# A change to a kernel

A Trainium2 kernel in Tile. Each change is traced through the code before it is run; then its result is given, and at the end why.

## The inputs

From the reference program:

~~~python
D_MODEL = 1024
BATCH = 1
SEQ = 512
DEPTH = 1
CHUNK = 64
Q_BLOCK = 128
MEM_LEN = 256
MIX_WIDTH = D_MODEL
FOX_WIDTH = MIX_WIDTH // 2
FOX_HEAD_DIM = 64
FOX_HEADS = FOX_WIDTH // FOX_HEAD_DIM
GLA_WIDTH = MIX_WIDTH - FOX_WIDTH
GLA_HEADS = 4
GLA_VALUE_DIM = GLA_WIDTH // GLA_HEADS
GLA_KEY_DIM = GLA_VALUE_DIM // 2
GLA_KEY_WIDTH = GLA_HEADS * GLA_KEY_DIM
GLA_GATE_RANK = 16
GLA_TAU = 16.0
XATTN_HEADS = 4
XATTN_HEAD_DIM = D_MODEL // XATTN_HEADS
D_FF = 4 * D_MODEL
EPS = 1e-6
IN_SIZES = (FOX_WIDTH, FOX_WIDTH, FOX_WIDTH, FOX_HEADS,
            GLA_KEY_WIDTH, GLA_KEY_WIDTH, GLA_WIDTH, GLA_GATE_RANK, GLA_WIDTH)
IN_WIDTH = sum(IN_SIZES)
HEAD_DIM = 64
DA_HEADS = 8
DA_V_DIM = 2 * HEAD_DIM
NSA_HEADS = 16
NSA_GROUPS = 2
NSA_HPG = NSA_HEADS // NSA_GROUPS
CMP_BLOCK = 32
CMP_STRIDE = 16
CMP_HIDDEN = 256
SLC_BLOCK = 64
SLC_TOPN = 16
WIN = 512
SLC_Q_BLOCK = 64
D_FF_2 = 2816
ROPE_THETA = 10000.0
NEG_INF = -1e30
FORCE_SCORE = 1e9
NSA_GATE_W = 3 * NSA_HEADS
def setup_inputs(seed=0):
    out = dict(first_inputs(seed))
    for name, value in second_inputs(seed + 1).items():
        if name != "x":
            out[name + "_2"] = value
    return out
def setup_inputs(seed=0):
    import zlib
    import numpy as np
    out = dict(_drawn_inputs(seed))
    spreads = {}
    factors = {'norm_mix_g': 2.891,
     'fox_b_f': 3.05,
     'fox_q_norm_g': 8.0,
     'fox_k_norm_g': 8.0,
     'gla_b_gate': 8.0,
     'gla_out_norm_g': 6.88,
     'norm_xattn_g': 8.0,
     'norm_mem_g': 8.0,
     'xattn_q_norm_g': 8.0,
     'xattn_k_norm_g': 8.0,
     'norm_mlp_g': 3.374,
     'ffn1_norm_2': 4.391,
     'mix_norm_2': 3.837,
     'da_head_norm_2': 35.056,
     'cmp_pos_2': 24.956,
     'ffn2_norm_2': 13.514}
    for name, (base, spread) in spreads.items():
        noise = np.random.default_rng([zlib.crc32(name.encode()), seed]).standard_normal(out[name].shape)
        drawn = base * np.exp(spread * noise) if base else spread * noise
        out[name] = __import__('jax').numpy.asarray(drawn.astype(out[name].dtype))
    for name, factor in factors.items():
        out[name] = (out[name] * factor).astype(out[name].dtype)
    return out
~~~

## The kernel

This version passes the check below. Parts that the changes do not touch are left out, as marked.

~~~python
from contextlib import ExitStack
import numpy as np
import concourse.bass as bass
import concourse.bacc as bacc
import concourse.tile as tile
from concourse import mybir
from concourse.bass_utils import run_bass_kernel_spmd
F32 = mybir.dt.float32
F32R = mybir.dt.float32r
BF16 = mybir.dt.bfloat16
I32 = mybir.dt.int32
AF = mybir.ActivationFunctionType
OP = mybir.AluOpType
AX = mybir.AxisListType
S = 512
D = 1024
ML = 256
EPS = 1e-6
FF2 = 2816
NEG = -1e30
GCOLS = {}
_c = 0
# ... lines 23 to 27 left out
NGC = _c
SMALLPAD = 16
# ... lines 30 to 33 left out
    wait = [None, None]
# ... lines 35 to 38 left out
        wait[i] = None
# ... lines 40 to 48 left out
LATER = "later"
def both(*gens):
    live = [[g, 1] for i, g in enumerate(gens) if g is not None]
    while live:
        for x in list(live):
            for _ in range(x[1]):
                try:
                    v = next(x[0])
                except StopIteration:
                    live.remove(x)
                    break
                if v is not LATER:
                    yield v
# ... lines 62 to 64 left out
    more = True
# ... lines 66 to 83 left out
def flush(g):
    for v in g:
        assert not callable(v) or v()
class Lines:
    def __init__(self, pool):
        self.pool = pool
    def tile(self, shape, dtype, name, **kw):
        step = 64 if dtype == BF16 else 32
        n = int(np.prod(shape[1:]))
        if n % step == 0:
            return self.pool.tile(shape, dtype, name=name, **kw)
        assert len(shape) == 2
        return self.pool.tile([shape[0], -(-n // step) * step], dtype, name=name, **kw)[:, :n]
class Net:
# ... lines 98 to 113 left out
    def ps(self, name="lin"):
        return self.psum[name].tile([128, 512], F32, name=name)
    def mm(self, out, lhsT, rhs, start, stop, **kw):
        self.nc.tensor.matmul(out, lhsT, rhs, start=start, stop=stop, **kw)
    def tt(self, out, in0, in1, op):
        self.nc.vector.tensor_tensor(out, in0, in1, op=op)
    def stt(self, out, in0, scalar, in1, op0, op1):
        self.nc.vector.scalar_tensor_tensor(out, in0, scalar, in1, op0=op0, op1=op1)
    def act(self, out, in_, func, **kw):
        self.nc.scalar.activation(out, in_, func, **kw)
    def lo(self, out, full, hi):
        self.tt(out, full, hi.bitcast(F32), OP.subtract)
    def T(self, tag, p=128, n=512):
        return self.tmp.tile([128, 512], F32, name="t" + tag, bufs=self.tb.get(tag, 2))[:p, :n]
    def R(self, n=512):
        return self.tmp.tile([128, 512], F32R, name="r", bufs=3)[:, :n]
    def split(self, src, pool, tag, n=512, hring=False, lring=False):
        hi = self.R(n) if hring else pool.tile([128, n], F32R, name=tag + "h")
        lo = self.R(n) if lring else pool.tile([128, n], F32R, name=tag + "l")
        self.act(hi, src, AF.Copy)
        self.lo(lo, src, hi)
        return hi, lo
    def gcol(self, name, i=0):
        return self.gc[:, GCOLS[name][0] + i:GCOLS[name][0] + i + 1]
    def wsub(self, ap, keep=None):
        _, kt, n = ap.shape
        raw = self.wraw.tile([128, 1024], F32, name="wraw")
# ... lines 141 to 143 left out
        for c in range(0, kt * n, step):
            m = min(step, kt * n - c)
            if keep:
                self.kept += 1
                t = keep.tile([128, 2, m], F32R, name=f"wk{self.kept}")
            else:
                t = self.wspl.tile([128, 2, 512], F32R, name="wspl")
# ... lines 151 to 157 left out
        ps = self.ps(bank)
# ... lines 159 to 173 left out
    def nat(self, w, X, ntok, evac, W=None):
        W = W or self.wsub(w[0]) + self.wsub(w[1])
# ... lines 176 to 187 left out
    def rsqrt(self, ps, m, d, eps=None):
        if m <= 8:
            v, r, t, o = (self.small.tile([128, 8], F32, name="rq" + x, bufs=2)[:, :m] for x in "vrto")
# ... lines 191 to 202 left out
    def token_rsqrt(self, sqs, n, d, sel):
        c = sel.shape[1]
        m = n // 128
        ps = self.ps("tr")
        for z, sq in enumerate(sqs):
            for i in range(m):
                self.mm(ps[:, i * c:(i + 1) * c], sq[:, i * 128:(i + 1) * 128], sel, z + i == 0,
                        z == len(sqs) - 1 and i == m - 1, skip_group_check=True)
        return self.rsqrt(ps[:, :m * c], m * c, d)
    def spread(self, r, n):
        ps = self.ps("tr")
        m = n // 128
        parts = self.small.tile([128, 2, 4], F32R, name="spr", bufs=2)
        self.act(parts[:, 0, :m], r, AF.Copy)
        self.lo(parts[:, 1, :m], r, parts[:, 0, :m])
        for i in range(m):
            for z in range(2):
                self.mm(ps[:, i * 128:(i + 1) * 128], parts[:, z, i:i + 1].to_broadcast([128, 128]), self.identr,
                        z == 0, z == 1)
        return ps[:, :n]
    def parts(self, h, g, k, n, pool):
        hi = pool.tile([128, n], F32R, name=f"x{k}h")
        lo = pool.tile([128, n], F32R, name=f"x{k}l")
        self.act(hi, h[k], AF.Copy, scale=self.gcol(g, k))
        self.stt(lo, h[k], self.gcol(g, k), hi.bitcast(F32), OP.mult, OP.subtract)
        return hi, lo
    def norm(self, h, g, n=S, pool=None, spool=None, X=None):
# ... lines 230 to 232 left out
        X = X or []
# ... lines 234 to 242 left out
        rb = spool.tile([128, n], F32, name="rstdb")
        self.act(rb, self.spread(rs, n), AF.Copy)
        rn = self.small.tile([128, n // 128], F32, name="rstdn", bufs=1) if spool is self.stat \
            else spool.tile([128, n // 128], F32, name="rstdn")
        self.nc.vector.tensor_copy(rn, rs)
        return X, rb, rn
    def out_proj(self, w, Y, scale=None, banks=("lin",)):
        for j in range(8):
            ps = yield from self.lin(w[j], Y, bank=banks[j % len(banks)])
            if scale is None:
                self.tt(self.h[j], ps, self.h[j], OP.add)
            else:
                self.stt(self.h[j], ps, scale, self.h[j], OP.mult, OP.add)
    def exps(self, ps, dst, rs):
        nm = self.small.tile([128, 1], F32, name="nm")
        self.nc.vector.tensor_reduce(nm, ps, axis=AX.X, op=OP.max, negate=True)
        self.act(dst, ps, AF.Exp, bias=nm, accum_out=rs)
    def softmax(self, ps, dst, factor=None):
        rs = self.small.tile([128, 1], F32, name="rs")
        self.exps(ps, dst, rs)
        ri = self.small.tile([128, 1], F32, name="ri")
        self.nc.vector.reciprocal(ri, rs)
        self.nc.gpsimd.tensor_scalar(dst, dst, ri, 1.0 if factor is None else factor, op0=OP.mult, op1=OP.mult)
    def causal(self, ps, qb):
        n = (qb + 1) * 128
        self.mm(ps[:, qb * 128:n], self.identb, self.maskb, False, True)
    @staticmethod
    def po(qb):
        return 128 * (qb * (qb + 1) // 2)
    def pt(self, P, kbs):
        ps = self.ps("tr")
        at, n = {}, 0
        for kb in kbs:
            at[kb] = n
            for qb in range(kb, 4):
                self.nc.tensor.transpose(ps[:, n:n + 128], P(qb, kb) if callable(P) else
                                         P[:, self.po(qb) + kb * 128:self.po(qb) + (kb + 1) * 128], self.ident)
                n += 128
        hi = self.ptp.tile([128, n], F32R, name=f"pth{kbs[0]}")
        lo = self.ptp.tile([128, n], F32R, name=f"ptl{kbs[0]}")
        self.act(hi, ps[:, :n], AF.Copy)
        self.lo(lo, ps[:, :n], hi)
        return at, (hi, lo), n // 128
# ... lines 286 to 302 left out
    def move(self, dst, src, q="lo"):
        self.q[q].dma_start(dst.bitcast(F32), src.bitcast(F32))
    def stacks(self, hi, lo, pool):
        U = pool.tile([128, 2, 512], F32R, name="qu")
        self.move(U[0:64, 0], hi[0:64], "hi")
        self.move(U[64:128, 0], lo[0:64])
        self.move(U[0:64, 1], lo[64:128])
        self.move(U[64:128, 1], hi[64:128], "hi")
        return U
    def dup(self, t, U, q="lo"):
        for j in range(2):
            for r in range(2):
                self.move(U[r * 64:(r + 1) * 64, j], t[j * 64:(j + 1) * 64], q)
        return U
    def fold(self, ps, dst):
        t = self.T("b", 64, 512)
        self.act(t, ps[64:128], AF.Copy)
        self.tt(dst, ps[0:64], t, OP.add)
    def head_tiles(self, w, X, rn, pool, gate, done, W=None):
        raw = pool.tile([128, 4, 256], F32, name="hraw", bufs=2)
        ss = self.small.tile([128, 16], F32, name="hss", bufs=2)
        def evac(i, ps):
            self.act(raw[:, i], ps, AF.Copy)
            sq = self.T("b")[:, :256]
            self.act(sq, ps, AF.Square)
            self.nc.vector.tensor_reduce(ss[:, 4 * i:4 * i + 4], sq.rearrange("p (h d) -> p h d", h=4),
                                         axis=AX.X, op=OP.add)
        yield from self.nat(w, X, 4, evac, W)
        yield LATER
# ... lines 332 to 340 left out
        for t in range(2):
            while not gate(t):
                yield lambda: gate(t)
            ps = self.ps("tr")
            for i in range(4):
                self.nc.tensor.transpose(ps[:, i * 128:(i + 1) * 128], raw[:, i, t * 128:(t + 1) * 128], self.ident)
            yield 4 * 109
            done(t, ps)
    def scaled_split(self, ps, gain, hi, lo):
        self.act(hi, ps, AF.Copy, scale=gain)
        self.stt(lo, ps, gain, hi.bitcast(F32), OP.mult, OP.subtract)
    def rope(self, src, dst):
        sw = self.T("b")
        for q in range(4):
            self.q["rope"].dma_start(sw[q * 32:(q + 1) * 32], src[(q ^ 1) * 32:(q ^ 1) * 32 + 32])
        self.tt(dst, src, self.cost, OP.mult)
        yield LATER
        self.nc.gpsimd.tensor_tensor(sw, sw, self.sint, op=OP.mult)
        self.tt(dst, dst, sw, OP.add)
    def nat_parts(self, ps, scale, hi, lo):
        self.act(hi, ps, AF.Copy, scale=scale)
        self.stt(lo, ps, scale, hi.bitcast(F32), OP.mult, OP.subtract)
    def run(self):
        tc, nc, a = self.tc, self.nc, self.a
        with ExitStack() as ctx:
            def pool(name, bufs, c=ctx, side=None):
                kw = {"side": side} if side else {}
                return Lines(c.enter_context(tc.tile_pool(name=name, bufs=bufs, **kw)))
            def psum(c, **kw):
                self.psum = {k: c.enter_context(tc.tile_pool(name="ps" + k, bufs=b, space=bass.MemoryType.PSUM))
                             for k, b in kw.items()}
            attn = dict(lin=3, s=2, tr=2, o=1)
            dense = dict(lin=6, tr=2)
            self.newpool = pool
            self.newpsum = psum
# ... lines 376 to 379 left out
            self.small = ctx.enter_context(tc.tile_pool(name="small", bufs=8))
            self.small.tile([128, SMALLPAD], F32, name="fill", bufs=1)
            self.stat = pool("stat", 1)
            self.spill = ctx.enter_context(tc.tile_pool(name="spill", bufs=1, space=bass.MemoryType.DRAM))
            hctx = ExitStack()
            ctx.enter_context(tc.tile_pool(name="top", bufs=1, side="right")).tile([128, 24], F32, name="top")
# ... lines 386 to 412 left out
    def stage(self, name):
        for k in range(8):
            self.dbg(f"h_{name}", self.h[k], k)
    def setup(self):
        nc, a = self.nc, self.a
        self.ones = self.const.tile([128, 128], F32, name="ones")
        nc.vector.memset(self.ones, 1.0)
        self.gc = self.const.tile([128, NGC + 11], F32, name="gc")
# ... lines 421 to 425 left out
        for k in range(8):
            if k == 1:
                self.miscw = self.wsub(a["t_misc"][0])
            t = self.hp.tile([128, S], F32, name=f"h{k}")
            nc.sync.dma_start(t, a["xT"][k])
            self.h.append(t)
        self.ident = self.const.tile([128, 128], F32, name="ident")
        nc.gpsimd.dma_start(self.ident, a["ident"])
        self.identr = self.const.tile([128, 128], F32R, name="identr")
        nc.gpsimd.tensor_copy(self.identr, self.ident)
        self.mhalf = self.const.tile([128, 32], F32, name="mhalf")
        nc.vector.memset(self.mhalf, -0.5)
    def warm(self, n):
        for _ in range(n):
            self.mm(self.ps("tr")[:, :128], self.ones, self.ones, True, True)
    def late_setup(self):
        nc, a = self.nc, self.a
        self.identb = self.const.tile([128, 128], BF16, name="identb")
        nc.gpsimd.tensor_copy(self.identb, self.ident)
        self.maskb = self.const.tile([128, 128], BF16, name="maskb")
        m = self.T("b")[:, :128]
# ... lines 447 to 453 left out
    def mixer(self):
# ... lines 455 to 457 left out
        X = [self.parts(self.h, "mix", k, S, self.xp) for k in range(8)]
# ... lines 459 to 468 left out
        Y = [None] * 8
# ... lines 470 to 476 left out
            def fill():
                yield from self.fox_in(X, rb, rn, p1, p2, y, gates, first, self.gla_proj(0, X, rb, rn, p0))
# ... lines 479 to 483 left out
            def fill():
                yield from self.gla_proj(1, X, rb, rn, p1)
                yield from self.gla_gate(X, rb, p1)
# ... lines 487 to 490 left out
        with ExitStack() as c:
            rp = self.newpool("memraw", 1, c)
            mem = []
            for k in range(8):
                t = rp.tile([128, ML], F32, name=f"mem{k}")
# ... lines 496 to 501 left out
    def rowsel(self, pool, **kw):
        sel = pool.tile([128, 8], F32R, name="sel", **kw)
        raw = self.wraw.tile([128, 1024], F32, name="wraw")[:, :8]
        self.nc.sync.dma_start(raw, self.a["foxsel"])
        self.act(sel, raw, AF.Copy)
        return sel
    def log_sigmoids(self, srcs):
# ... lines 509 to 514 left out
        for e, (src, bias, rows) in zip(es, srcs):
            m = self.T("b")[rows]
            self.act(e, e, AF.Ln, bias=1.0)
            self.nc.vector.tensor_scalar(m, src, bias, 0.0, op0=OP.add, op1=OP.min)
            self.tt(m, m, e, OP.subtract)
            yield m
    def fox_in(self, X, rb, rn, p1, p2, y, gate, first, other):
        nc, a = self.nc, self.a
        r8 = slice(0, 8)
        def gates():
            mt = p1.tile([64, 512], F32, name="misc")
            self.tt(mt, gate[:64], rb[:64], OP.mult)
            yield LATER
            g2 = self.tmp.tile([64, 256], F32, name="g2", bufs=1)
            nc.sync.dma_start(g2[32:64], a["gate2"])
            srcs = [(mt[0:8], self.gcol("bf")[0:8], r8)]
            for i in range(2):
                ps = self.ps("s")
                self.mm(ps, g2[32:64, i * 128:(i + 1) * 128], mt[32:64], True, True)
                srcs.append((ps, self.gcol("bgate", i), slice(0, 128)))
            ls = self.log_sigmoids(srcs)
            c = self.T("a")
            on = self.T("a", 8)
            nc.vector.memset(on, 1.0)
            nc.vector.tensor_tensor_scan(c[r8], on, next(ls), 0.0, op0=OP.mult, op1=OP.add)
            cm = p1.tile([128, 512], F32R, name="cm")
            nc.vector.memset(cm.bitcast(F32), 0.0)
            self.act(cm[0:8], c[r8], AF.Copy)
            self.lo(cm[32:40], c[r8], cm[0:8])
            self.foxc = (cm, self.rowsel(self.small, bufs=1))
# ... lines 545 to 547 left out
            for i in range(2):
                cs = y.tile([128, 512], F32, name=f"cs{i}")
                nc.vector.tensor_tensor_scan(cs, rs, next(ls), 0.0, op0=OP.mult, op1=OP.add)
                self.cs.append(cs)
            yield 2 * 858
        V = p1.tile([128, 4, 8, 2, 64], F32R, name="foxv")
        self.foxv = V
        K = {}
        def key(g):
            def done(t, ps):
                kh, kl = self.R(), self.R()
                self.scaled_split(ps, self.gcol("foxk"), kh, kl)
                K[2 * g + t] = [self.dup(z, p2.tile([128, 2, 512], F32R, name=n), q)
                                for z, n, q in ((kh, "kd", "hi"), (kl, "kl", "lo"))]
            yield from self.head_tiles(a["n_fqk"][2 + g], X, rn, p1, lambda t: self.foxs >= 2 * (2 * g + t) - 2, done,
                                       None if g else first)
        def query(g):
            def done(t, ps):
                qh, ql = self.R(), self.R()
                self.scaled_split(ps, self.gx[:, 0:1], qh, ql)
                self.foxp[2 * g + t] = (*K[2 * g + t], self.stacks(qh, ql, p2))
            yield from self.head_tiles(a["n_fqk"][g], X, rn, p1, lambda t: self.foxs >= 2 * (2 * g + t) - 2, done)
        def value(g):
            def evac(i, ps):
                p = ps.rearrange("p (h d) -> p h d", h=4)
                self.nat_parts(p, rn[:, i:i + 1], V[:, i, 4 * g:4 * g + 4, 0, :], V[:, i, 4 * g:4 * g + 4, 1, :])
            yield from self.nat(a["n_fv"][g], X, 4, evac)
            self.foxvok[g] = True
        yield from pipe([key(0), gates(), query(0), value(0), other, key(1), query(1), value(1)])
    def fox_scores(self, h, P):
# ... lines 578 to 581 left out
        KD, KL, U = self.foxp[t]
        cm, sel = self.foxc
        for qb in range(4):
            n = (qb + 1) * 128
            q = slice(qb * 128, n)
            ps = self.ps("s")
            self.mm(ps[:, :n], U[:, j, q], KD[:, j, :n], True, False)
# ... lines 589 to 593 left out
    def fox(self, Y, y, p2):
        yt = {}
        def tail(h, P):
            t, j = divmod(h, 2)
            while not self.foxvok[t // 2]:
                yield lambda: self.foxvok[t // 2]
            o = self.ps("o")
            yield from self.av(o, P, lambda kb: [(self.foxv[:, kb, h], 0), (self.foxv[:, kb, h], 1)], True, True)
            if j == 0:
                yt[t] = p2.tile([128, 512], F32, name="yt", bufs=1)
            self.fold(o, yt[t][64 * j:64 * j + 64])
            if j:
                self.dbg("fox", yt[t], t)
                Y[t] = self.split(yt[t], y, f"y{t}")
        prev = None
        for h in range(8):
            P = p2.tile([128, 1280], F32, name="P")
# ... lines 611 to 613 left out
    def gla_proj(self, i, X, rb, rn, p1):
# ... lines 615 to 617 left out
        ps = yield from self.lin(a["t_gqk"][i], X)
        q = p1.tile([128, 512], F32, name=f"gq{i}")
# ... lines 620 to 624 left out
        ps = yield from self.lin(a["t_gqk"][2 + i], X)
# ... lines 626 to 629 left out
        k2 = p1.tile([128, 512], F32, name=f"gk{i}")
        self.tt(k2, k, e, OP.mult)
        G["kd"][i] = k2
        dd = self.small.tile([128, 8], F32, name=f"gdc{i}", bufs=1)
# ... lines 634 to 638 left out
        self.tt(k, k, e, OP.mult)
        ps = self.ps("tr")
        for t in range(4):
            nc.tensor.transpose(ps[:, t * 128:(t + 1) * 128], k[:, t * 128:(t + 1) * 128], self.ident)
        yield 4 * 109
        kk = p1.tile([128, 4, 128], F32, name=f"gkn{i}")
        nc.vector.tensor_copy(kk, ps.rearrange("p (t c) -> p t c", t=4))
        G["kn"][i] = kk
        V = p1.tile([128, 4, 256], F32, name=f"glav{i}")
        def evac(z, ps):
            self.act(V[:, z], ps, AF.Copy, scale=rn[:, z:z + 1])
        yield from self.nat(a["n_gv"][i], X, 4, evac)
        G["v"][i] = V
    def gla_gate(self, X, rb, p1):
        a, G = self.a, self.G
        for h in range(4):
            ps = yield from self.lin(a["t_gr"][h], X)
            g = p1.tile([128, 512], F32, name=f"gr{h}")
            self.tt(g, ps, rb, OP.mult)
            self.act(g, g, AF.Silu)
            G["gr"][h] = g
    def gla(self, Y, y, p1, p2):
        nc, a = self.nc, self.a
        mk = p1.tile([128, 4, 128], I32, name="glamask")
        nc.sync.dma_start(mk, a["glamask"])
        G = self.G
        for i in range(2):
# ... lines 666 to 668 left out
            qz = p2.tile([128, 2, 512], F32, name="gqz")
            kz = p2.tile([128, 4, 2, 128], F32, name="gkz")
            for j in range(2):
                r, z = (slice(64 * x, 64 * x + 64) for x in (j, 1 - j))
                nc.gpsimd.memset(qz[z, j], 0.0)
                nc.gpsimd.tensor_copy(qz[r, j], qd[r])
                nc.gpsimd.memset(kz[z, :, j], 0.0)
                nc.gpsimd.tensor_copy(kz[r, :, j], kn[r])
            sp = p1.tile([128, 8, 128], F32, name=f"gsp{i}")
            nc.vector.memset(sp[:, 0], 0.0)
            A = []
            for j in range(2):
                ps = self.ps("s")
                for t in range(4):
                    s = slice(t * 128, (t + 1) * 128)
                    self.mm(ps[:, s], kd[:, s], qz[:, j, s], True, True)
                At = p2.tile([128, 4, 128], F32, name="gA")
# ... lines 686 to 689 left out
            for n in range(7):
                ds = self.ps("s")
                self.mm(ds[:, :256], kz[:, n // 2, n % 2], V[:, n // 2], True, True)
                for j in range(2):
                    r = slice(64 * j, 64 * j + 64)
                    self.stt(sp[r, n + 1], sp[r, n], dc[r, n:n + 1], ds[r, 128 * j:128 * j + 128], OP.mult, OP.add)
                yield 2 * 214
            for j in range(2):
                h = 2 * i + j
                o = self.ps("o")
                for t in range(4):
                    s = slice(t * 128, (t + 1) * 128)
                    self.mm(o[:, s], V[:, t, j * 128:(j + 1) * 128], A[j][:, t], t == 0, False, skip_group_check=True)
                    for n in (2 * t, 2 * t + 1):
                        if n:
                            cc = slice(n * 64, n * 64 + 64)
                            self.mm(o[:, cc], sp[:, n], qz[:, j, cc], False, n == 7, skip_group_check=True)
                    yield 3 * 214
                og = p2.tile([128, 512], F32, name="go")
# ... lines 709 to 720 left out
    def xattn(self):
# ... lines 722 to 726 left out
        KK, VV, Q = [None] * 4, [None] * 4, [None] * 4
        X, rb, _ = self.norm(self.h, "xat")
        Y = [None] * 8
        def norm256(ws, X, rb, n, gains, tag):
            qs, sqs = [], []
            for w in ws:
# ... lines 733 to 738 left out
                sqs.append(sq)
            nc.gpsimd.tensor_tensor(sqs[0], sqs[0], sqs[1], op=OP.add)
            sqs = sqs[:1]
            yield LATER
# ... lines 743 to 752 left out
        def key(h):
            KK[h] = yield from norm256([a["t_xk"][2 * h + i] for i in range(2)], M, mrb, ML,
                                       [self.gcol("xk", i) for i in range(2)], "k")
        def value(h):
            V = p2.tile([128, 2, 2, 256], F32R, name="xv")
            def evac(i, ps):
                self.nat_parts(ps, mrn[:, i:i + 1], V[:, i, 0], V[:, i, 1])
            yield from self.nat(a["n_xv"][h], M, 2, evac)
            VV[h] = V
        def query(h):
            Q[h] = yield from norm256([a["t_xq"][2 * h + i] for i in range(2)], X, rb, S,
                                      [self.gx[:, 1 + i:2 + i] for i in range(2)], "q")
        def proj():
            yield from pipe([f(h) for h in range(4) for f in (key, value, query)])
        def scores(h, P):
# ... lines 768 to 770 left out
            for qb in range(4):
                q = slice(qb * 128, qb * 128 + 128)
                ps = self.ps("s")
                for i in range(2):
# ... lines 775 to 779 left out
        def tail(h, P):
            V = VV[h]
            pt = []
            for m in range(2):
                ps = self.ps("tr")
                for qb in range(4):
                    nc.tensor.transpose(ps[:, qb * 128:(qb + 1) * 128], P[:, qb, m * 128:(m + 1) * 128], self.ident)
                hi = self.ptp.tile([128, 512], F32R, name="pth", bufs=2)
                lo = self.ptp.tile([128, 512], F32R, name="ptl", bufs=2)
                self.act(hi, ps, AF.Copy)
                self.lo(lo, ps, hi)
                pt.append((hi, lo))
# ... lines 792 to 801 left out
        def main():
            prev = None
            for h in range(4):
                P = p2.tile([128, 4, 256], F32, name="xP")
                yield from both(scores(h, P), prev)
                prev = tail(h, P)
            yield from prev
        def fill():
            yield from proj()
            yield from self.out_proj(a["t_xo"], Y)
        weave(main(), fill(), 3)
        self.memctx.close()
    def mlp(self):
# ... lines 815 to 817 left out
        def go():
            for half in range(2):
                U = []
                for i in range(16):
                    ps = yield from self.lin(a["t_m1"][16 * half + i], X)
                    t = self.T("a")
                    self.stt(t, ps, 0.0, rb, OP.max, OP.mult)
                    self.act(t, t, AF.Square)
                    U.append(self.split(t, up, f"u{i}"))
                yield from self.out_proj([a["t_m2"][j][:, 16 * half:16 * half + 16] for j in range(8)], U)
        flush(go())
    def swiglu(self, g, w1, w3, w2, last=False):
# ... lines 830 to 832 left out
        def go():
            for half in range(2):
                U = []
# ... lines 836 to 848 left out
    def ffn1(self):
        self.swiglu("f1", "t_f1a", "t_f1b", "t_f1c")
    def ffn2(self):
        self.swiglu("f2", "t_f2a", "t_f2b", "t_f2c", True)
    def mix2(self, hctx, densepsum):
        nc, a = self.nc, self.a
        hd = self.spill.tile([8, 128, S], F32, name="hspill")
        YD, YN = [None] * 8, [None] * 8
        GA = [None] * 8
        with ExitStack() as r0:
            with ExitStack() as l0:
                z = None
                with ExitStack() as r1:
                    with ExitStack() as l1:
                        rp = self.newpool("rope", 1, l1)
                        self.cost = rp.tile([128, 512], F32, name="cost")
                        nc.sync.dma_start(self.cost, a["cosT"])
                        self.sint = rp.tile([128, 512], F32, name="sint")
                        nc.sync.dma_start(self.sint, a["sinT"])
                        self.ptp = self.newpool("ptp", 1, l1)
                        with ExitStack() as c:
                            self.newpsum(c, lin=3, s=2, tr=2, o=1)
                            self.tmp = self.tmpn
                            X, rb, rn = self.norm(self.h, "mix2")
# ... lines 873 to 881 left out
                            self.cpos = n1.tile([128, 32], F32, name="cpos")
# ... lines 883 to 895 left out
                                def ready(t):
                                    h = int(t[1])
                                    return {"k": self.das >= h - 1, "q": self.das >= h - 1 and f"k{h}" not in seq,
                                            "v": self.dat >= 2 * h, "p": True, "n": True}[t[0]] \
                                        and (t not in last or not any(x in seq for x in ("k7", "q7", "v3")))
# ... lines 901 to 918 left out
                        with ExitStack() as c:
                            self.newpsum(c, lin=1, s=3, tr=3, o=1)
                            n2 = self.newpool("ns2", 2, c)
                            G = [None] * 8
                            ng = 2
                            def keep(to, w, j, name):
                                ps = yield from self.lin(w[j], X)
                                to[j] = z.tile([128, 512], F32, name=f"{name}{j}")
                                self.tt(to[j], ps, rb, OP.mult)
                            def order():
                                more = [keep(GA, a["t_ga"], j, "ga") for j in range(8)]
                                more += [keep(G, a["t_gb"], j, "mg") for j in range(ng)]
                                t = 2
                                while t < 8 or more:
                                    if t < 8 and self.nst >= 2 * (t - 1) or not more:
                                        yield self.nsa_q(t, X, rb, nq)
                                        t += 1
                                    else:
                                        yield more.pop(0)
                            def fill():
                                yield from pipe(order())
# ... lines 940 to 945 left out
                        zero = z.tile([128, 1], F32, name="zero")
                        nc.vector.tensor_scalar(zero, YN[7][:, 0:1], 0.0, 0.0, op0=OP.max, op1=OP.min)
                        zp = self.newpool("zp", 1, l1, "right")
                        for j in range(ng, 8):
                            G[j] = zp.tile([128, 512], F32, name=f"mg{j}")
                        def merge():
                            Z = []
# ... lines 953 to 965 left out
                            Z = [self.split(t, zp, f"z{k}") for k, t in enumerate(YN)]
                            for j in range(8):
                                ps = yield from self.lin(a["t_pns"][j], Z)
                                self.tt(G[j], ps, G[j], OP.mult)
                                self.tt(G[j], G[j], GA[j], OP.add)
                        flush(merge())
                        GX = [self.split(m, self.xp, f"x{j}") for j, m in enumerate(G)]
        self.hp = self.newpool("hp2", 1, self.hctx, "right")
        self.h = [self.hp.tile([128, S], F32, name=f"h{k}") for k in range(8)]
# ... lines 975 to 978 left out
    def da_key(self, h, X, rb, p2):
        while self.das < h - 1:
            yield lambda: self.das >= h - 1
        ps = yield from self.lin(self.a["t_kda"][h], X)
        k0 = self.T("a")
        self.tt(k0, ps, rb, OP.mult)
        k1 = self.T("c")
        yield from self.rope(k0, k1)
        z = self.split(k1, p2, "k", hring=True, lring=True)
        self.dak[h] = [self.dup(t, p2.tile([128, 2, 512], F32R, name=n), q)
                       for t, n, q in zip(z, ("kd", "kl"), ("hi", "lo"))]
    def da_query(self, h, X, rb, p2):
        ps = yield from self.lin(self.a["t_qda"][h], X)
        q0 = self.T("a")
        self.stt(q0, ps, 0.125, rb, OP.mult, OP.mult)
        q1 = self.T("c")
        yield from self.rope(q0, q1)
        qh, ql = self.split(q1, p2, "q", hring=True, lring=True)
        self.dap[h] = (*self.dak[h], self.stacks(qh, ql, p2))
    def da_value(self, pair, X, rn, p1):
        while self.dat < 2 * pair:
            yield lambda: self.dat >= 2 * pair
        V = []
        def evac(i, ps):
            v = p1.tile([128, 2, 256], F32R, name="dav", bufs=5)
            self.nat_parts(ps, rn[:, i:i + 1], v[:, 0], v[:, 1])
            V.append(v)
        yield from self.nat(self.a["n_vda"][pair], X, 4, evac)
        self.dav[pair] = V
    def da(self, Y, y, p1, p2):
        nc, a = self.nc, self.a
        S0 = self.S0 = y.tile([128, 32], F32, name="das")
# ... lines 1011 to 1015 left out
        ls = p1.tile([128, 3], F32, name="lams")
        nl = ls[:, 2:3]
        ls = ls[:, 0:2]
        nc.vector.tensor_reduce(ls, pr, axis=AX.X, op=OP.add)
        self.act(ls, ls, AF.Exp)
        self.tt(nl, ls[:, 1:2], ls[:, 0:1], OP.subtract)
        nc.vector.tensor_scalar(nl, nl, -LAM0, None, op0=OP.add)
        def scores(h, A):
            while self.dap[h] is None:
                yield lambda: self.dap[h] is not None
            KD, KL, U = self.dap[h]
            for qb in range(4):
                n = (qb + 1) * 128
                q = slice(qb * 128, n)
                Aq = A[:, self.po(qb):self.po(qb) + n]
                for j in range(2):
# ... lines 1032 to 1038 left out
                    else:
                        P = p2.tile([128, 512], F32, name="P1")[:, :n]
                        s1 = self.small.tile([128, 1], F32, name="rs")
                        self.exps(ps[:, :n], P, s1)
                        c = self.small.tile([128, 1], F32, name="ri")
                        nc.vector.reciprocal(c, s1)
                        nc.vector.tensor_scalar(c, c, nl, s0, op0=OP.mult, op1=OP.mult)
                    yield 2 * max(n, 256) / 2.4 + 56
                self.stt(Aq, P, c, Aq, OP.mult, OP.add)
            self.das = h + 1
        def tail(h, A):
            pair, hh = divmod(h, 2)
            while self.dav[pair] is None:
                yield lambda: self.dav[pair] is not None
            V = self.dav[pair]
            o = self.ps("o")
            dv = slice(hh * 128, hh * 128 + 128)
            yield from self.av(o, A, lambda kb: [(V[kb][:, 0, dv], 0), (V[kb][:, 0, dv], 1), (V[kb][:, 1, dv], 0)],
                               True, True)
            Y[h] = y.tile([128, 512], F32, name=f"y{h}")
            self.act(Y[h], o, AF.Copy)
            self.dat = h + 1
        prev = None
        for h in range(8):
            A = p2.tile([128, 1280], F32, name="P")
# ... lines 1064 to 1066 left out
    def da_norm(self, Y, Z, p):
        nc = self.nc
        self.stt(self.S0, self.S0, EPS, self.S0, OP.mult, OP.mult)
        sums = self.ps("tr")
        sel = self.rowsel(p)
        rows = p.tile([128, 512], F32R, name="rows")
# ... lines 1073 to 1082 left out
        yield
        ps = self.ps("tr")
        for i in range(4):
            nc.tensor.transpose(ps[:8, i * 128:(i + 1) * 128], r[:, 8 * i:8 * i + 8], self.ident)
        self.act(rows[0:8], ps[:8], AF.Copy)
        self.lo(rows[32:40], ps[:8], rows[0:8])
        yield
        for h in range(8):
            ps = self.ps("tr")
            self.mm(ps, sel[:, h:h + 1].to_broadcast([128, 128]), rows, True, True)
            z = self.T("a")
# ... lines 1094 to 1096 left out
    def nsa_key(self, b, X, rb, p1):
        ps = yield from self.lin(self.a["t_c4"][2 + b], X)
        k0 = self.T("a")
        self.tt(k0, ps, rb, OP.mult)
        k1 = self.T("c")
        yield from self.rope(k0, k1)
        kh, kl = self.split(k1, None, "k", hring=True, lring=True)
        if "kb" not in self.N:
            self.N["kb"] = [p1.tile([128, 2, 2, 512], F32R, name="kb" + x) for x in "hl"]
        for U, t, q in zip(self.N["kb"], (kh, kl), ("hi", "lo")):
            self.dup(t, U[:, b], q)
    def nsa_gates(self, X, rb, p1):
        nc, a = self.nc, self.a
        cmask = p1.tile([128, 4, 2, 32], BF16, name="cmask")
        raw = self.wraw.tile([128, 1024], F32, name="wraw")
        nc.sync.dma_start(raw[:, :256], a["cmask"])
        nc.vector.tensor_copy(cmask, raw[:, :256].rearrange("p (a b c) -> p a b c", a=4, b=2))
        cval = p1.tile([128, 4], F32, name="cval")
        nc.sync.dma_start(cval, a["cval"])
        ps = yield from self.lin(a["t_gns"][0], X, m=48)
        gT = self.T("a", 48)
        self.tt(gT, ps[:48], rb[:48], OP.mult)
        ps = self.ps("tr")
        for i in range(4):
            nc.tensor.transpose(ps[:, i * 48:(i + 1) * 48], gT[:, i * 128:(i + 1) * 128], self.ident[:48, :48])
        gate = p1.tile([128, 4, 16, 3], F32, name="gate")
        g2 = gate.rearrange("p a b c -> p (a b c)")
        nc.vector.tensor_scalar(g2, ps[:, :192], -80.0, None, op0=OP.max)
        self.act(g2, g2, AF.Exp, scale=-1.0)
        nc.vector.tensor_scalar(g2, g2, 1.0, None, op0=OP.add)
        nc.vector.reciprocal(g2, g2)
        gv = p1.tile([128, 4, 16], F32, name="gv")
# ... lines 1129 to 1131 left out
    def nsa_values(self, X, rn, p1):
        V = p1.tile([128, 4, 2, 2, 2, 64], F32R, name="nsv")
        def evac(i, ps):
            p = ps.rearrange("p (b g d) -> p b g d", b=2, g=2)
            for b in range(2):
                self.nat_parts(p[:, b], rn[:, i:i + 1], V[:, i, b, :, 0, :], V[:, i, b, :, 1, :])
        yield from self.nat(self.a["n_vsw"][0], X, 4, evac)
        self.N["v"] = V
    def nsa_q(self, t, X, rb, p2):
        while self.nst < 2 * (t - 1):
            yield lambda: self.nst >= 2 * (t - 1)
        ps = yield from self.lin(self.a["t_qn"][t], X)
        qc = p2.tile([128, 512], F32, name="qc")
        self.stt(qc, ps, 0.125, rb, OP.mult, OP.mult)
        q1 = self.T("c")
        yield from self.rope(qc, q1)
        qh, ql = self.split(q1, None, "q", hring=True, lring=True)
        self.nq[t] = (qc, self.stacks(qh, ql, p2))
    def nsa(self, Y, z, p1, p2):
# ... lines 1151 to 1153 left out
        def cmp_scores(t):
# ... lines 1155 to 1159 left out
            for qb in range(4):
                q = slice(qb * 128, qb * 128 + 128)
                self.mm(ps[:, qb * 64:qb * 64 + 64], qc[:, q], kcT[:, g], qb == 0, False, skip_group_check=True)
            self.mm(ps[:, :256], self.identb, cmask.rearrange("p a b c -> p (a b c)"), False, True,
                    skip_group_check=True)
            c8 = ps[:, :256].rearrange("p (a c) -> p a c", c=32)
            m8 = self.small.tile([128, 8], F32, name="m8", bufs=2)
            nc.vector.tensor_reduce(m8, c8, axis=AX.X, op=OP.max)
            Pc = p2.tile([128, 8, 2, 32], F32, name="Pc", bufs=1)
# ... lines 1169 to 1171 left out
            s8 = self.small.tile([128, 8], F32, name="s8", bufs=2)
            nc.vector.tensor_reduce(s8, Pc[:, :, 0], axis=AX.X, op=OP.add)
            nc.vector.reciprocal(s8, s8)
            self.tt(s8.rearrange("p (a b) -> p a b", b=2), s8.rearrange("p (a b) -> p a b", b=2),
# ... lines 1176 to 1180 left out
        def cmp_tail(t):
            Pc = cpt[t]
            ps = self.ps("tr")
            for qb in range(4):
                nc.tensor.transpose(ps[:, qb * 128:(qb + 1) * 128],
                                    Pc[:, 2 * qb:2 * qb + 2].rearrange("p b r c -> p (b r c)"), self.ident)
            ct = p2.tile([128, 512], F32R, name="ct", bufs=1)
            self.act(ct, ps, AF.Copy)
            for r in (slice(32, 64), slice(96, 128)):
                self.lo(ct[r], ps[r], ct[r])
            yield 4 * 109
            cpt[t] = ct
        def scores(h, b, P):
# ... lines 1194 to 1197 left out
            U = self.nq[t][1]
            kh, kl = KB
            if b == 0:
# ... lines 1201 to 1205 left out
                P0 = p2.tile([128, 2, 128], F32, name="P0")
                nm = self.small.tile([128, 2], F32, name="nm2")
                nc.vector.tensor_reduce(nm, p2b, axis=AX.X, op=OP.max, negate=True)
                rs = self.small.tile([128, 2], F32, name="rs2")
                for x in range(2):
                    self.act(P0[:, x], p2b[:, x], AF.Exp, bias=nm[:, x:x + 1], accum_out=rs[:, x:x + 1])
                ri = self.small.tile([128, 2], F32, name="ri2")
# ... lines 1213 to 1218 left out
            for qb in range(1, 4):
                n = (qb + 1) * 128
                q = slice(qb * 128, n)
                ps = self.ps("s")
                self.mm(ps[:, :n], U[:, j, q], kh[:, b, g, :n], True, False)
# ... lines 1224 to 1230 left out
        def tail(h, b, P):
            t, j = divmod(h, 2)
            g = t // 4
            if b == 0:
                if j == 0:
                    yield from cmp_tail(t)
                    Y[t] = z.tile([128, 512], F32, name=f"yn{t}")
# ... lines 1238 to 1241 left out
            def block(qb, kb):
                at = self.po(qb) - 128 + kb * 128
                return P[:, at:at + 128] if qb else P0[:, b]
# ... lines 1245 to 1250 left out
        for h in range(16):
            if h % 2 == 0:
                yield from both(cmp_scores(h // 2), None)
            for b in range(2):
                P = p2.tile([128, 1152], F32, name="P")
# ... lines 1256 to 1260 left out
    def cmp_in(self, i, X, rb, p1):
        nc, a = self.nc, self.a
        p2 = self.tmp
        ps = yield from self.lin(a["t_c4"][i], X)
# ... lines 1265 to 1273 left out
        B = p1.tile([128, 4, 2, 2, 2, 64], F32R, name="nsv")
        B = B.rearrange("p a b c d e -> p (a b c d e)").rearrange("p (k z g n) -> p k z g n", k=16, z=2, g=2)
        pos = self.cpos[:, 16 * i:16 * i + 16]
        for g in range(2):
            v = bass.AP(tensor=sh[g].tensor, offset=sh[g].offset, ap=[list(sh[g].ap[0]), [2, 16], [16, 31]])
            t = self.T("c").rearrange("p (k n) -> p k n", k=16)
            nc.vector.memset(t[:, :, 31:32], 0.0)
            self.tt(t[:, :, 0:31], v, pos[:, :, None].to_broadcast([128, 16, 31]), OP.add)
            self.act(B[:, :, 0, g], t, AF.Copy)
            self.lo(B[:, :, 1, g], t, B[:, :, 0, g])
        self.B[i] = B
    def compress(self, i, p1):
        nc, a = self.nc, self.a
        p2 = self.tmp
        if True:
            w2 = p2.tile([128, 2, 128], F32, name="cw2", bufs=2)
            nc.sync.dma_start(w2, a["cw2"][i])
            for c in range(4):
                W = self.wsub(a["cw1"][i][:, 4 * c:4 * c + 4])
                if c == 0:
                    yield LATER
                    B = self.B[i].rearrange("p k z g n -> p k (z g n)")
                    pc = self.ps()
                for k, (h, l) in enumerate(W):
                    for m in range(2):
                        w, o = slice(128 * m, 128 * m + 128), 128 * m
                        self.mm(pc[:, o:o + 128], h[:, w], B[:, 4 * c + k], c + k + m == 0, False,
                                skip_group_check=True)
                        self.mm(pc[:, o:o + 64], l[:, w], B[:, 4 * c + k, :64], False, c + k == 6,
                                skip_group_check=True)
                yield 8 * 110
            yield LATER
            x = p2.tile([128, 128], F32, name="cx", bufs=1)
            pz = pc[:, :256].rearrange("p (m z n) -> p m z n", m=2, z=2)
            x3 = x.rearrange("p (m n) -> p m n", m=2)
            self.act(x3, pz[:, :, 1], AF.Copy)
            self.tt(x3, pz[:, :, 0], x3, OP.add)
            u = p2.tile([128, 128], F32, name="cu", bufs=1)
            self.tt(u, x, x, OP.mult)
            nc.vector.tensor_scalar(u, u, 0.044715, 1.0, op0=OP.mult, op1=OP.add)
            self.tt(u, u, x, OP.mult)
            nc.vector.tensor_scalar(u, u, -50.0, None, op0=OP.max)
            self.act(u, u, AF.Exp, scale=-2.0 * float(np.sqrt(2.0 / np.pi)))
            nc.vector.tensor_scalar(u, u, 1.0, None, op0=OP.add)
            nc.vector.reciprocal(u, u)
            H = p2.tile([128, 2, 64], F32, name="ch", bufs=1)
            self.tt(H.rearrange("p m n -> p (m n)"), x, u, OP.mult)
            yield LATER
            if i == 0:
                ps = self.ps()
                for m in range(2):
                    self.mm(ps[:, :64], w2[:, m], H[:, m], m == 0, m == 1)
                kc = p1.tile([128, 2, 64], F32, name="kcT")
                nc.vector.memset(kc, 0.0)
                for j in range(2):
# ... lines 1329 to 1331 left out
            else:
                Vc = p1.tile([128, 2, 2, 2, 64], F32R, name="vc")
                nc.gpsimd.memset(Vc.bitcast(F32), 0.0)
                for g in range(2):
                    ps = self.ps()
                    H4 = p2.tile([128, 2, 4, 32], F32, name="cr", bufs=1)
# ... lines 1338 to 1340 left out
                    for j in range(2):
                        r = slice(64 * j, 64 * j + 64)
                        self.act(Vc[r, j, g, 0], ps[r, :64], AF.Copy)
                        self.lo(Vc[r, j, g, 1], ps[r, :64], Vc[r, j, g, 0])
                self.N["vc"] = Vc
            yield 4 * 213
    def out_final(self, w, Y, scale):
# ... lines 1348 to 1352 left out
        hg = [self.xp.tile([128, S], F32R, name=f"x{k}h").bitcast(F32) for k in range(8)]
        def add(j, ps, sl):
            h = self.h[j][:, sl]
            self.stt(h, ps, scale, h, OP.mult, OP.add)
            sq = acc[:, sl] if j == 0 else self.T("b")[:, sl]
            self.act(sq, h, AF.Square)
            if 0 < j < 7:
                self.tt(acc[:, sl], acc[:, sl], sq, OP.add)
            self.act(hg[j][:, sl], h, AF.Copy, scale=self.gcol("fin", j))
            return sq
        def norm(sq, sl, eng=0):
# ... lines 1364 to 1366 left out
            rb = self.T("c")[:, :256]
            self.act(rb, ps, AF.Copy)
            for k in range(8):
                o = hg[k][:, sl]
# ... lines 1371 to 1375 left out
        W = {}
        A, B = slice(0, 256), slice(256, 512)
        for j in range(8):
            if j < 8 - nk:
                ps = yield from self.lin(w[j], Y)
                add(j, ps, slice(0, 512))
                continue
            W[j] = self.wsub(w[j][:, :8], keep) + self.wsub(w[j][:, 8:], keep)
            ps = yield from self.lin(w[j], [(h[:, A], l[:, A]) for h, l in Y], 256, parts=W[j])
            sq = add(j, ps[:, :256], A)
        first = norm(sq, A)
        for j in range(8 - nk, 8):
            ps = yield from self.lin(w[j], [(h[:, B], l[:, B]) for h, l in Y], 256, parts=W[j])
            sq = add(j, ps[:, :256], B)
            next(first, None)
        flush(first)
        flush(norm(sq, B, 1))
LAM0 = 0.8 - 0.6 * float(np.exp(-0.3 * 0))
def _tiles(w):
    k, n = w.shape
    return np.ascontiguousarray(w.reshape(k // 128, 128, n // 128, 128).transpose(2, 1, 0, 3))
def _nat(w):
    return np.ascontiguousarray(w.reshape(2, 4, 128, w.shape[1] // 256, 256).transpose(3, 0, 2, 1, 4))
def _cols(v):
    return v.reshape(-1, 128).T
def _consts():
    f = np.float32
    c = {}
    c["ident"] = np.eye(128, dtype=f)
    i = np.arange(128)
    c["maskneg"] = np.where(i[None, :] <= i[:, None], 0.0, NEG).astype(f)
# ... lines 1407 to 1426 left out
def layout(inputs):
    g = {k: np.asarray(v) for k, v in inputs.items()}
    f = np.float32
    A = _consts()
# ... lines 1431 to 1473 left out
    two = lambda v: np.concatenate([v, v]).reshape(128, 1)
# ... lines 1475 to 1481 left out
def kernel(**inputs):
    A = layout(inputs)
    nc = bacc.Bacc("TRN2", target_bir_lowering=False, num_devices=1)
    aps = {n: nc.dram_tensor("in_" + n, v.shape, mybir.dt.from_np(v.dtype), kind="ExternalInput").ap()
           for n, v in A.items()}
    aps["out"] = nc.dram_tensor("outT", (8, 128, S), F32, kind="ExternalOutput").ap()
    with tile.TileContext(nc, schedule_with_timeline_sim=True) as tc:
        Net(tc, aps).run()
    r = run_bass_kernel_spmd(nc, [{"in_" + n: v for n, v in A.items()}], core_ids=[0])
    return np.ascontiguousarray(r.results[0]["outT"].reshape(D, S).T).reshape(1, S, D)
~~~

## The check

Each version is built for the chip and then run in the instruction-level simulator with its race detector on. The run must end, and the outputs must be finite and agree with the reference within bounds. A version can fail by a data race, a semaphore race, a deadlock, NaN or inf, wrong values, a read of memory that it has not written, or a refusal by the build. The simulator fills memory that was never written with NaN and refuses most reads of bytes that still belong to an earlier tile. Tile gives a tile its slot at its first write; tiles of one tag take their slots in the order in which the code first writes them, while other ready work may be reordered; a deadlock over slots is found when the kernel is built.

## Change 1, to the kernel above

~~~diff
--- before.py
+++ after.py
@@ -1295,16 +1295,18 @@
                     B = self.B[i].rearrange("p k z g n -> p k (z g n)")
                     pc = self.ps()
                 for k, (h, l) in enumerate(W):
-                    for m in range(2):
-                        w, o = slice(128 * m, 128 * m + 128), 128 * m
-                        self.mm(pc[:, o:o + 128], h[:, w], B[:, 4 * c + k], c + k + m == 0, False,
-                                skip_group_check=True)
-                        self.mm(pc[:, o:o + 64], l[:, w], B[:, 4 * c + k, :64], False, c + k == 6,
-                                skip_group_check=True)
-                yield 8 * 110
+                    self.mm(pc[:, :256], B[:, 4 * c + k], h, c + k == 0, False)
+                    self.mm(pc[:, :256], B[:, 4 * c + k], l, False, c + k == 6)
+                yield 8 * 120
+            xs = self.T("b")[:, :256]
+            self.act(xs, pc[:, :256], AF.Copy)
             yield LATER
+            px = self.ps("tr")
+            for m in range(2):
+                w = slice(128 * m, 128 * m + 128)
+                nc.tensor.transpose(px[:, w], xs[:, w], self.ident)
             x = p2.tile([128, 128], F32, name="cx", bufs=1)
-            pz = pc[:, :256].rearrange("p (m z n) -> p m z n", m=2, z=2)
+            pz = px[:, :256].rearrange("p (m z n) -> p m z n", m=2, z=2)
             x3 = x.rearrange("p (m n) -> p m n", m=2)
             self.act(x3, pz[:, :, 1], AF.Copy)
             self.tt(x3, pz[:, :, 0], x3, OP.add)
~~~

### Trace

1. The diff has one file and one hunk, in `compress`.
   - The eight matmuls per chunk (per k: two m, h and l) become two per k. The operands swap: `B[:, 4 * c + k]` is now stationary and `h` or `l` is moving. The output is `pc[:, :256]` in a "lin" bank. `skip_group_check` is dropped and the flags become `c + k == 0` and `c + k == 6`.
   - The yield changes from 8 * 110 to 8 * 120.
   - New `xs = self.T("b")[:, :256]`, written by ScalarE from `pc` before `yield LATER`.
   - New `px = self.ps("tr")`, with two transposes of `xs` into columns 0-127 and 128-255.
   - `pz` is now a view of `px`, with the same rearrange.

2. Shapes of the new matmul. `B` is "p k (z g n)" with z=2, g=2, n=32, so `B[:, 4 * c + k]` is [128, 128] F32R. For `h`, `w2` is [128, 2, 128], so hidden is 256, and the old slices `h[:, w]` ran over 0-127 and 128-255. Could `h` be wider than 256? The body of `wsub` is partly left out. Its raw tile holds 1024 columns for four k tiles, and `_, kt, n = ap.shape` makes each slice n wide; 4 × 256 = 1024 agrees with n = 256. The contraction is 128 partitions on both sides and the output is 128 partitions by 256 columns, 1 KiB of a 2 KiB bank. Both operands are F32R, as before; `T("b")` is F32 and does not enter these matmuls.

3. Flags by hand.
   - c=0, k=0: the h matmul has start=True and the l matmul start=False.
   - c=0, k=1: both are False, so they accumulate.
   - c=2, k=1: sum 3, no start and no stop.
   - c=3, k=2: sum 5, no stop.
   - c=3, k=3: sum 6, and the l matmul has stop=True.
   
   Can 6 occur earlier? The maxima are 3 and 3, so only the last pair gives 6; 0 occurs only at the first. There are 32 matmuls in one group over one identical region.

4. Accumulation bits. The Trainium skill's PSUM page says a starting matmul clears the bits of its whole bank in the written quadrants, and that later ones add where the bit is set. All 128 partitions and the same 256 columns are written every time, so each later matmul adds. The old code used the relaxed check; its m=1 columns were never started and its l writes covered only 64 columns. Could the stricter check now object? The group opens, accumulates in place and closes before any read. `pc` is a separate bank from whatever other generators write during the yields, so no second group opens there.

5. Arithmetic. Row i of `pc` is an index of (z g n), column j a hidden unit. Row block z=0 holds B hi times (Wh + Wl); z=1 holds B lo times (Wh + Wl). The old code had no lo·Wl product; the added term is second order and brings the sum closer to the exact product. Are the rows n=31 defined? `nc.vector.memset(t[:, :, 31:32], 0.0)` precedes the split, so hi and lo are 0 there.

6. Transposes. For m=0, `px[j, 0 + i] = xs[i, j]`; for m=1, `px[j, 128 + i] = xs[i, 128 + j]`. So `px` column 128·m + 64·z + (g n) at partition j is hidden 128·m + j. The old `pc` had partition = hidden within m and column o + (z g n). The view "p (m z n)" with m=2, z=2 gives n=64, the same indices. `x3` adds z=1 to z=0 and everything downstream (`u`, `H`, `w2[:, m]`) sees the old layout. `self.ident` is F32 [128, 128] and `xs[:, w]` F32 [128, 128] in SBUF; the output is F32 in PSUM, as for `raw` in `head_tiles`.

7. Every byte read of `xs` is written by the Copy over [:, :256]; columns 256-511 of the slot are never read. `px` columns 0-255 are written by the two transposes before `pz` is read. The transposes share a bank on disjoint columns and neither accumulates, so clearing the bits does no harm; the data stays.

8. Engine legality. The Copy reads PSUM on ScalarE and writes F32 to SBUF. The add takes one PSUM input, `pz[:, :, 0]`, and `x3` from SBUF. The two-PSUM-input rule is not touched.

9. Ordering. PE writes `pc`, ScalarE reads `pc` and writes `xs`, PE reads `xs`, ScalarE and VectorE read `px`. Tile tracks each of these pairs through tiles, and no manual semaphore or raw access pattern is added. The old reads of `pc` after `yield LATER` are gone, so its "lin" slot is freed earlier.

10. Slots of tag "b". `xs` lives across `yield LATER`; can it close a cycle? Suppose two later "b" tiles are coded in that gap, the second waiting for the slot of `xs`. Release needs the two transposes, which need `xs`, `ident` and a "tr" slot. A cycle needs a "tr" tile coded before `px` whose writer or reader depends on that waiting "b" tile. In this phase the printed "b" writers are the ropes of `da_key`, `da_query`, `nsa_key` and `nsa_q`, each holding `sw` across one LATER as well. The "tr" users running alongside are transposes of `A` in the `da` tail, whose tiles derive from heads whose queries were already done; gate transposes in `nsa_gates` read tag "a". A whole head would have to be queried, scored and transposed inside one LATER gap. `pipe` and `weave` are left out, so the exact interleaving cannot be formed; no printed line shows such a chain.

11. Slots of tag "tr". The bank `px` is released after `self.act(x3, ...)` and `self.tt(x3, ...)`, with no yield between its writing and those reads. Nothing between them in the code takes another "tr" tile, so with two slots it is released by work that depends only on earlier tiles. `cx` has one buffer as before, its last reader being the product into `H`.

12. Space. No new SBUF tag appears: `T("b")` in the same pool already serves `rope`, at 512 F32 columns. PSUM keeps the same eight banks, lin 3, s 2, tr 2, o 1.

13. Weighing. Layout, flags, dtypes and reads all close. The riskiest new access is the transposes' read of `xs` across `yield LATER` while ropes also take "b" tiles; the code line `px = self.ps("tr")` with its immediate consumers leaves it with no dependence on later "b" tiles in the printed text. The hidden scheduling leaves a small chance of a slot cycle. The forecast is that the version passes.

Verdict before the run: it passes the check (chance of passing: 88 in 100).

### Result

The version passed the check.

## Why change 1 passed

A near version failed with a data race:

~~~text
PsumBankConflict: PSUM bank conflict (core 0): PE WRITE(tr_11219) and the earlier PE WRITE(tr_11219) both use PSUM bank 6, partitions 0-31, and nothing orders them: the earlier instruction is PE instruction #6345 and engine PE is only synchronized with PE instructions through #6338. PSUM collision: two Tensor Engine matmuls from different row tiles (stationary operands at SBUF partitions 0 and 64, tiling mode 64x128) write the same PSUM bank quadrant (partitions 0-127 and 0-127) without ordering. The PE array runs different row tiles of one tiling mode concurrently; on trn2 this is NRT error 1004 (PSUM_COLLISION) at 4 or more fp32 columns per matmul and silently wrong sums at 1-2 columns.
[cut]
~~~

From that version to this one:

~~~diff
--- before.py
+++ after.py
@@ -1304,9 +1304,11 @@
             px = self.ps("tr")
             for m in range(2):
-                for z in range(2):
-                    r = slice(64 * z, 64 * z + 64)
-                    self.mm(px[:, 64 * m:64 * m + 64], xs[r, 128 * m:128 * m + 128], self.ident[r, r], z == 0, z == 1)
+                w = slice(128 * m, 128 * m + 128)
+                nc.tensor.transpose(px[:, w], xs[:, w], self.ident)
             x = p2.tile([128, 128], F32, name="cx", bufs=1)
-            self.act(x, px[:, :128], AF.Copy)
+            pz = px[:, :256].rearrange("p (m z n) -> p m z n", m=2, z=2)
+            x3 = x.rearrange("p (m n) -> p m n", m=2)
+            self.act(x3, pz[:, :, 1], AF.Copy)
+            self.tt(x3, pz[:, :, 0], x3, OP.add)
             u = p2.tile([128, 128], F32, name="cu", bufs=1)
             self.tt(u, x, x, OP.mult)
~~~

The easiest place to break is the recombination of the two `z` halves after the operands are swapped: `xs` holds the hi rows on partitions 0-63 and the lo rows on 64-127. The near version summed them on the PE. `self.mm(px[:, 64 * m:64 * m + 64], xs[r, ...], self.ident[r, r], z == 0, z == 1)` contracts over partitions 0-63 for z=0 and 64-127 for z=1, both into the same columns of one "tr" bank.

The message names that case: stationary operands at SBUF partitions 0 and 64, tiling mode 64x128, both writing bank 6, with PE instruction #6345 unordered against the later write. The deciding rule, from the message and from the Trainium skill's PSUM page, is that different row tiles of one tiling mode must not write one bank quadrant concurrently; program order on the PE does not separate them.

Here `nc.tensor.transpose(px[:, w], xs[:, w], self.ident)` reads all 128 partitions, so both transposes use the full array and no second row tile exists. The sum moves off the PE: ScalarE copies `pz[:, :, 1]` into `x3`, then `self.tt(x3, pz[:, :, 0], x3, OP.add)` adds the other half, with only one PSUM input. The swapped matmuls into `pc` also contract over all 128 partitions.

The trace in hindsight. The forecast was right. Step 6 decided the layout: its full 128 by 128 operands are also what avoids the collision, though no step asked about row tiles. Step 7 closed the shared bank with "disjoint columns and neither accumulates", which answers the bits but not that hazard.

Step 1 is false in "The eight matmuls per chunk": the old loops ran 4 k × 2 m × 2 = 16 per chunk, and the new ones run 4 × 2 = 8. Step 3's total of 32 is right.

Steps 2 and 10 rested partly on left-out lines of `wsub`, `pipe` and `weave`. The result settles the open slot doubt over "b" and "tr" for this build. A run on a chip is not run.

To carry over. When a change sums partition halves by matmuls on slices such as 0-63 and 64-127, check whether those row tiles write the same PSUM bank and quadrant; a contraction over all 128 partitions, with the halves added afterwards on VectorE, avoids that.
